# A change to a kernel

A Trainium2 kernel in raw Bass. Each change is traced through the code before it is run; then its result is given, and at the end why.

## The inputs

From the reference program:

~~~python
D_MODEL = 1024
BATCH = 1
SEQ = 1024
DEPTH = 2
RG_WIDTH = D_MODEL // 2
RG_BLOCKS = 8
RG_BLOCK = RG_WIDTH // RG_BLOCKS
CONV_WIDTH = 4
RG_C = 8.0
GLA_HEADS = 4
GLA_VDIM = D_MODEL // 2
GLA_KDIM = GLA_VDIM // 2
GLA_HK = GLA_KDIM // GLA_HEADS
GLA_HV = GLA_VDIM // GLA_HEADS
GLA_LOWRANK = 16
GLA_GATE_TAU = 16.0
GLA_CHUNK = 64
EVEN_IN = 2 * RG_WIDTH + 2 * GLA_KDIM + 2 * GLA_VDIM + GLA_LOWRANK
MIX_WIDTH = RG_WIDTH + GLA_VDIM
FOX_HEADS = 16
FOX_HD = D_MODEL // FOX_HEADS
FOX_BLOCK = 128
ODD_IN = 4 * D_MODEL + FOX_HEADS
D_FF = 4 * D_MODEL
N_EVEN = (DEPTH + 1) // 2
N_ODD = DEPTH // 2
ALPHA = (2 * DEPTH) ** 0.25
BETA = (8 * DEPTH) ** -0.25
LN_EPS = 1e-5
RMS_EPS = 1e-6
DEPTH_2 = 1
D_MIX = D_MODEL
D_A = D_MIX // 2
D_B = D_MIX - D_A
HEADS_A = 4
HEAD_DIM_A = D_A // HEADS_A
HEADS_B = 8
CHUNK = 128
CONV_B_WIDTH = 31
D_FF_2 = 2816
CONV_F_WIDTH = 3
D_IN = 2 * D_A + 2 * D_B
DEEPNORM_ALPHA = (2.0 * DEPTH_2) ** 0.25
_first_inputs = second_inputs
def setup_inputs(seed=0):
    out = dict(first_inputs(seed))
    for name, value in second_inputs(seed + 1).items():
        if name != "x":
            out[name + "_2"] = value
    return out
def setup_inputs(seed=0):
    import zlib
    import numpy as np
    out = dict(_drawn_inputs(seed))
    spreads = {}
    factors = {'ev_conv_b': 2.803,
     'ev_rg_ba': 44.453,
     'ev_rg_bx': 31.743,
     'ev_gla_w_up': 2.748,
     'ev_gla_b_up': 8.0,
     'ev_gla_norm_g': 6.141,
     'od_b_f': 32.28,
     'od_q_norm_g': 8.0,
     'od_k_norm_g': 8.0,
     'mlp_b1': 3.722,
     'mlp_b2': 2.675,
     'ln1_g_2': 2.69}
    for name, (base, spread) in spreads.items():
        noise = np.random.default_rng([zlib.crc32(name.encode()), seed]).standard_normal(out[name].shape)
        drawn = base * np.exp(spread * noise) if base else spread * noise
        out[name] = __import__('jax').numpy.asarray(drawn.astype(out[name].dtype))
    for name, factor in factors.items():
        out[name] = (out[name] * factor).astype(out[name].dtype)
    return out
~~~

## The kernel

This version passes the check below. Parts that the changes do not touch are left out, as marked.

~~~python
from contextlib import ExitStack, contextmanager
import numpy as np
import concourse.bass as bass
from concourse import mybir
F32 = mybir.dt.float32
F32R = mybir.dt.float32r
ALU = mybir.AluOpType
ACT = mybir.ActivationFunctionType
P = 128
D = 1024
SEQ = 1024
HALF = 512
# ... lines 13 to 89 left out
        self.after = {}
# ... lines 91 to 206 left out
def build(nc, A, out):
    ctx = ExitStack()
    with ctx:
        base = 16512
        end = nc.sbuf_usable_end
        def at(name, shape, offset, dt=F32):
            size = int(np.prod(shape[1:])) * 4
            assert offset + size <= end, (name, offset + size, end)
# ... lines 215 to 495 left out
        def _(pe):
# ... lines 497 to 680 left out
                    pe.wait_ge(S("mod_ready"), 5)
                up(0, 1)
                up(1, 1)
                t_u(n + 1, 0, 0, 1)
                up(2, 1)
                t_u(n + 1, 0, 2, 3)
                up(3, 1)
                t_u(n + 1, 0, 4, 5)
                down(BY_BLOCK[1][0:4], 1, True)
                t_u(n + 1, 0, 6, 7)
                down(BY_BLOCK[1][4:8], 1, False)
            h_ready = Tally(pe, S("h_ready"), 2)
            def even():
                ph, turn_w = PH["even"], [0]
                def tile():
                    turn_w[0] += 1
                    return w_tile(ph, turn_w[0] - 1)
                def first_x(k):
                    if k < 4:
                        t_u(0, 0, 4 + k)
                        if k == 3:
                            ada_columns(blocks(ADSS[1]), lambda i: slice(8 + i, 9 + i), 5)
                    else:
                        if k == 4:
                            pe.wait_ge(S("x_in1"), 16)
                        t_u(0, 1, k - 4)
                def first_y(k):
                    if k >= 4:
                        t_u(0, 1, k)
                def gate_row(k):
                    if k == 3:
                        pe.wait_ge(S("mod_ready"), 3)
                        t_gate(0)
                def gates(c):
                    for h in range(2):
                        pe.wait_ge(S("xc_ready"), 2 * c + h + 1)
                        pe.wait_ge(S("wg_in"), 64 * (c + 1))
                        for w in (WGA, WGX):
                            b = a_bank()
                            pe.matmul(bank(b), w[:, :], XC[:, half(h)], start=True, stop=True).then_inc(done, 1)
                def rows(c):
                    t = tile()
                    pe.wait_ge(S("m_ready"), c + 1)
                    out_rows([(t, MH, ML)])
                def mod_columns(r):
                    pe.wait_ge(S("t_free"), T_AT["g", 0, 1] + 1)
                    ada_columns(blocks(ADRS[r % 2]), lambda i: slice(8 * r - 8 + i, 8 * r - 7 + i))
                for c in range(4):
                    x, y = tile(), tile() if c else None
                    if c == 0:
                        u_item(x, 0, fresh=0, between=first_x)
                        y = tile()
                        u_item(y, 0, between=first_y)
                        u_item(x, 1, fresh=0)
                        u_item(y, 1)
                    else:
                        u_item(x, 0)
                        u_item(y, 0)
                        if c == 1:
                            ada_columns(blocks(ADRS[0]), lambda i: slice(16 + i, 17 + i), 5)
                        u_item(x, 1, between=gate_row if c == 1 else None)
                        u_item(y, 1)
                    gates(c)
                    if c:
                        rows(c - 1)
                    if c >= 2:
                        mod_columns(c - 1)
                t = tile()
                for h in range(2):
                    u_item(t, h, width=16)
                rows(3)
                for p in range(2):
                    if p == 0:
                        pe.wait_ge(S("wup_in"), 16)
                        a_free.wait_at(NA)
                    for h in range(2):
                        b = a_bank()
                        pe.matmul(bank(b), WUP[:, p * P:(p + 1) * P], ZL[:, half(h)],
                                  start=True, stop=True).then_inc(done, 1)
                    for i in range(2):
# ... lines 761 to 771 stand in the diff
                        for t in range(4):
                            mm = pe.transpose(PS[:, b * HALF + t * P:b * HALF + (t + 1) * P],
                                              B[4][:, (4 * g + t) * P:(4 * g + t + 1) * P], IDENT[:, :])
                        mm.then_inc(done, 1)
                    for hh in range(2):
                        r = slice(64 * hh, 64 * hh + 64)
                        for g in range(2):
                            b = d_bank()
                            for t in range(4):
                                c = slice((4 * g + t) * P, (4 * g + t + 1) * P)
                                mm = pe.matmul(PS[:, b * HALF + t * P:b * HALF + (t + 1) * P],
                                               B[3][r, c], B[5][r, c], start=(t == 0), stop=(t == 3),
                                               skip_group_check=True)
                            mm.then_inc(done, 1)
                    def states(t):
                        for e in range(2):
                            b = d_bank()
                            r = slice(64 * e, 64 * e + 64)
                            for i in range(2):
                                mm = pe.matmul(PS[:, b * HALF + i * 256:b * HALF + (i + 1) * 256],
                                               B[6][r, (t + i) * P:(t + i + 1) * P], VT[r, t + i, :],
                                               start=(i == 0), stop=(i == 1), skip_group_check=True)
                            mm.then_inc(done, 1)
                    def mixed(u):
                        hh, h = u % 2, u // 2
                        r = slice(64 * hh, 64 * hh + 64)
                        b = a_bank()
                        for t in range(4 * h, 4 * h + 4):
                            o = PS[:, b * HALF + (t % 4) * P:b * HALF + (t % 4 + 1) * P]
                            pe.matmul(o, VT[:, t, hh * P:(hh + 1) * P], ATT[:, hh, t, :],
                                      start=(t % 4 == 0), stop=False, skip_group_check=True)
                        for n in range(8 * h, 8 * h + 8):
                            o = PS[:, b * HALF + (n % 8) * 64:b * HALF + (n % 8 + 1) * 64]
                            mm = pe.matmul(o, STT_[r, n, :], B[5][r, n * 64:(n + 1) * 64],
                                           start=False, stop=(n % 8 == 7), skip_group_check=True)
                        mm.then_inc(done, 1)
                    def squares(u):
                        pe.wait_ge(S("gsq"), 4 * p + u + 1)
                        if 4 * p + u >= 2:
                            pe.wait_ge(S("gla_std"), 4 * p + u - 1)
                        pe.matmul(bank(6 + u % 2), ONES[:, :], GSQ[u % 2][:, :], start=True, stop=True)\
                            .then_inc(S("gla_sum"), 1)
                    a_free.wait_at(NA)
                    d_free.wait_at(ND - 4)
                    states(0)
                    states(2)
                    t = tile()
                    u_item(t, 0)
                    states(4)
                    u_item(t, 1)
                    states(6)
                    t = tile()
                    u_item(t, 0)
                    u_item(t, 1)
                    pe.wait_ge(S("mod_ready"), 4)
                    d_free.wait_at(ND)
                    mixed(0)
                    mixed(1)
                    squares(0)
                    mixed(2)
                    squares(1)
                    mixed(3)
                    squares(2)
                    squares(3)
                    out = [(tile(), GMH[hh], GML[hh]) for hh in range(2)]
                    pe.wait_ge(S("m_ready"), 4 + 4 * p + 2)
                    out_rows(out, (0,))
                    if p == 1:
                        pe.wait_ge(S("gla_std"), 8)
                        t_gate(1)
                    pe.wait_ge(S("m_ready"), 4 + 4 * p + 4)
                    out_rows(out, (1,))
            A_BANK = [5, 5, 6, 6, 5, 5, 6, 6, 5, 6, 5, 6, 5, 6, 5, 6]
            A_PREV = [-2, 0, -1, 2, 1, 4, 3, 6, 5, 7, 8, 9, 10, 11, 12, 13]
            WIDE = [sum(1 for j in range(i) if j % NT >= 4) for i in range(2 * NT * 8 + 1)]
            def odd(fresh):
                w0 = PH["odd"]["W"]
                a, af = S("od_a"), S("od_af")
                def odd_tile(name, p):
                    j = odd_at[name, p]
# ... lines 852 to 1206 left out
        def _(act):
# ... lines 1208 to 1265 left out
                    at_row += k
            for dst, src in rest[:10]:
                act.dma_start(dst, src).then_inc(S("prow_in"), 16)
            act.wait_ge(S("ct_done"), 1)
            act.activation(CS[:, :], bank(4, NK), ACT.Silu).then_inc(S("cs_ready"), 1)
            for dst, src in rest[10:]:
                act.dma_start(dst, src).then_inc(S("prow_in"), 16)
            act.wait_ge(S("consts"), 1)
            act.activation(IDENTR[:, :], IDENT[:, :], ACT.Copy).then_inc(S("ident_r"), 1)
            act.wait_ge(S("pv_done"), 1)
            chain.done(act.activation(PV[:, 0:n_ptile * P], PS[:, 6 * HALF:6 * HALF + n_ptile * P], ACT.Copy))
            act.sem_inc(S("pv_ready"), 1)
            lam, le, ll = pv("ev_rg_lam", 0, 4), vec("le", 4), vec("ll", 4)
            chain.done(act.activation(le, lam, ACT.Abs))
            chain.done(act.activation(le, le, ACT.Exp, scale=-1.0))
            act.activation(ll, le, ACT.Ln, bias=1.0).then_inc(S("lam_e"), 1)
            def even():
                go = Tally(act, S("gla_o"))
                def ev_bank(key):
                    gd.wait_at(EV_AT[key] + 1)
                    turn[0] += 1
                    return bank((turn[0] - 1) % NA)
                def issue(*js):
                    for j in js:
                        if j >= 3:
                            act.wait_ge(S("ada_step"), 2 * NK + j - 2)
                        r, k = j // NK, j % NK
                        src = A["ada_w"][0, 0 if r == 0 else 1].rearrange("(k p) m -> p k m", p=P)
                        m = 2 * D if r == 0 else (r - 1) * D
                        act.dma_start(ADR[j % 3][:, :], src[:, k, m:m + D]).then_inc(S(f"ada_in{j % 3}"), 16)
                def xr(c, h):
                    b = ev_bank(("x", c, h))
                    if c and h == 0:
                        act.wait_ge(S("xc_ready"), 2 * c)
                        act.wait_ge(S("rg_gx"), c)
                    act.activation(XR[:, 3 + h * HALF:3 + (h + 1) * HALF], b, ACT.Copy)
                    free(act.activation(XC[:, half(h)], b, ACT.Identity, bias=pv("ev_conv_b", c),
                                        scale=pv("ev_conv_w", 12 + c)))
                def yr(c, h):
                    b = ev_bank(("y", c, h))
                    free(act.activation(YG[c % 2][:, half(h)], b, ACT.Gelu_apprx_tanh))
                def gates(c):
                    if c == 0:
                        act.wait_ge(S("lam_ready"), 1)
                    else:
                        act.wait_ge(S("m_ready"), c)
                    for h in range(2):
                        free(act.activation(GR[:, half(h)], ev_bank(("ga", c, h)), ACT.Sigmoid, bias=pv("ev_rg_ba", c)))
                        free(act.activation(GI[:, half(h)], ev_bank(("gx", c, h)), ACT.Sigmoid, bias=pv("ev_rg_bx", c)))
                    mine.wait_at(0)
                    act.activation(AA[:, :], GR[:, :], ACT.Exp, scale=vec("lam8", 4)[:, c:c + 1])
                    chain.done(act.activation(TH[:, :], GR[:, :], ACT.Tanh, scale=vec("lam8n", 4)[:, c:c + 1]))
                    act.activation(HS[:, :], AA[:, :], ACT.Square).then_inc(S("rg_a"), 1)
                def root(c):
                    act.wait_ge(S("rg_th"), c + 1)
                    act.activation(TH[:, :], TH[:, :], ACT.Sqrt).then_inc(S("rg_a"), 1)
                def high(c):
                    if c:
                        gd.wait_at(EV_AT["r", c - 1, 15] + 1)
                    act.wait_ge(S("rg_hs"), c + 1)
                    act.activation(MH[:, :], HS[:, :], ACT.Copy).then_inc(S("rg_a"), 1)
                def scale_x(*ts):
                    for t in ts:
                        act.activation(X[:, t, :], X[:, t, :], ACT.Copy, scale=ALPHA_1).then_inc(S("x_ready"), 1)
                act.wait_ge(S("mod_ready"), 1)
                t_u(0, 0, 0, 1, 2, 3)
                act.wait_ge(S("mod_ready"), 2)
                t_u(0, 0, 4, 5, 6, 7)
                gate_blocks(0)
                issue(0, 1, 2)
                t_u(0, 1, 0, 1, 2, 3)
                xr(0, 0)
                t_u(0, 1, 4, 5, 6, 7)
                yr(0, 0)
                issue(3)
                xr(0, 1)
                issue(4)
                yr(0, 1)
                issue(5)
                gates(0)
# ... lines 1346 to 1376 stand in the diff
                        bu = pv("ev_gla_b_up", p)
                        act.activation(B[0][:, half(h)], b, ACT.Identity, bias=bu)
                        free(act.activation(B[2][:, half(h)], b, ACT.Abs, bias=bu))
                    mine.wait_at(0)
                    chain.done(act.activation(B[2][:, :], B[2][:, :], ACT.Exp, scale=-1.0))
                    act.activation(B[3][:, :], B[2][:, :], ACT.Ln, bias=1.0).then_inc(S("z_ready"), 1)
# ... lines 1383 to 1388 stand in the diff
                    act.activation(DEC[:, :], B[1][:, 63::64], ACT.Exp, scale=1 / 16)
                    act.activation(B[4][:, :], B[4][:, :], ACT.Exp, scale=1 / 16).then_inc(S("exps"), 1)
                    for t in range(NT):
                        free(act.activation(VT[:, t, :], ev_bank(("v", p, t))[:, 0:256], ACT.Copy))
                    act.wait_ge(S("qk_ready"), 3 * p + 3)
                    for i in range(2):
                        for h in range(2):
                            free(act.activation(B[2 + i][:, half(h)], ev_bank(("g", p, i, h)), ACT.Silu))
                    def square(u):
                        b = ev_bank(("o", p, u))
                        if u >= 2:
                            act.wait_ge(S("m_ready"), 4 + 4 * p + u - 1)
                        act.activation(OO[u % 2][:, :], b, ACT.Copy)
                        act.activation(GSQ[u % 2][:, :], b, ACT.Square).then_inc(S("gsq"), 1)
                        act.wait_ge(S("gsq"), 4 * p + u + 1)
                        act.sem_inc(S("a_free"), 1)
                        mine.skip()
                    def root_o(u):
                        act.wait_ge(S("gla_sum"), 4 * p + u + 1)
                        act.activation(GRS[:, :], bank(6 + u % 2), ACT.Sqrt, bias=EPSR[:, :], scale=1.0 / P)\
                            .then_inc(S("gla_std"), 1)
                    def high_o(u):
                        go.take()
                        act.activation(GMH[u % 2][:, half(u // 2)], OO[u % 2][:, :], ACT.Copy).then_inc(S("gmh"), 1)
                    square(0)
                    square(1)
                    root_o(0)
                    high_o(0)
                    square(2)
                    root_o(1)
                    high_o(1)
                    square(3)
                    root_o(2)
                    high_o(2)
                    root_o(3)
                    high_o(3)
                    if p == 1:
                        t_gate(1)
                gd.skip(len(EV_ITEMS))
                block_stds(0)
                t_u(1, 0, *range(NK))
            h_done = Tally(act, S("h_ready"))
            def mlp(l):
                n = 1 + 2 * l
                def relu(it, h, i):
                    b = a_bank()
                    h_done.take()
                    settle()
                    r = SQ[i % 2]
                    b1 = PV[:, bass.ds(it * 4 + (pcol["mlp_b1"] + 32 * l + i), 1)]
                    free(act.activation(r[:, :], b, ACT.Relu, bias=b1))
                    mine.wait_at(0)
                    act.activation(HH[:, i, :], r[:, :], ACT.Square)
                    act.activation(r[:, :], r[:, :], ACT.Square).then_inc(S("hh_ready"), 1)
                block_stds(1)
                relu(0, 0, 0)
                t_rows(n, 0, 1)
                relu(0, 0, 1)
                t_rows(n, 2, 3)
                relu(0, 0, 2)
                t_u(n, 1, 0, 1)
                relu(0, 0, 3)
                t_u(n, 1, 2, 3)
                t_u(n, 1, 4, 5, 6, 7)
                gd.skip(8)
                act.wait_ge(S("u_ready1"), NK * (n + 1))
                for i in range(4):
                    relu(0, 1, i)
                gd.skip(8)
                if l == 0:
                    act.wait_ge(S("x_res"), res_dve(1))
                    act.wait_ge(S("x_ready"), res_pool(1))
                pairs = [(gd, 24), (mine, 8), (h_done, 8)] + ([(ada_step, 16)] if l == 0 else [])
                with rounds(act, 6, *pairs) as it:
                    for h in range(2):
                        for i in range(4):
                            for k in (2 * i, 2 * i + 1) if l == 0 else ():
                                if k < 2:
                                    ada_step.wait_at(0)
                                else:
# ... lines 1469 to 1491 left out
            def odd():
# ... lines 1493 to 1506 left out
                def evict(p, u):
# ... lines 1508 to 1511 left out
                    if u >= 8:
                        if p == 1 and u == 8:
                            act.wait_ge(S("x_res"), res_dve(2))
                            act.wait_ge(S("x_ready"), res_pool(2))
# ... lines 1516 to 1635 left out
            def spatial():
# ... lines 1637 to 1716 left out
                act.wait_ge(S("x_ready"), res_pool(4))
# ... lines 1718 to 1801 left out
        def _(dve):
# ... lines 1803 to 1864 left out
            def x_ready(n, h):
                if n == 0:
                    dve.wait_ge(S("x_ready"), NT)
                    return
                if h == 0:
                    dve.wait_ge(S("x_res"), res_dve(n))
                dve.wait_ge(S("x_ready"), res_pool(n) - (0 if h else 4))
# ... lines 1872 to 1935 left out
            dve.tensor_scalar(vec("lam8n", 4), ll, -8.0, None, ALU.mult).then_inc(S("lam_ready"), 1)
            first_modulation(1)
            def even():
                steps = [0]
                def ada(count):
                    for _ in range(count):
                        j = steps[0]
                        steps[0] += 1
                        r, k = j // NK, j % NK
                        ada_in[j % 3].take(16)
                        if (r, k) == (3, 0):
                            dve.wait_ge(S("ada_done"), 4)
                        ada_add(ADRS[r % 2][:, :], ADR[j % 3][:, :], k)
                def conv(c, h):
                    af.wait_at(EV_A["x", c, h] + 1)
                    xc = XC[:, half(h)]
                    for k in range(2, -1, -1):
                        ins = dve.scalar_tensor_tensor(out=xc, in0=XR[:, k + h * HALF:k + h * HALF + HALF],
                                                       scalar=pv("ev_conv_w", 4 * k + c), in1=xc,
                                                       op0=ALU.mult, op1=ALU.add)
                        if k:
                            chain.done(ins)
                        else:
                            ins.then_inc(S("xc_ready"), 1)
                def lru_gates(c):
                    dve.wait_ge(S("rg_a"), 3 * c + 1)
                    dve.scalar_tensor_tensor(out=TH[:, :], in0=HS[:, :], scalar=1.0, in1=TH[:, :],
                                             op0=ALU.add, op1=ALU.mult).then_inc(S("rg_th"), 1)
                    af.wait_at(EV_A["gx", c, 1] + 1)
                    dve.wait_ge(S("xc_ready"), 2 * c + 2)
                    dve.tensor_tensor(GI[:, :], GI[:, :], XC[:, :], ALU.mult).then_inc(S("rg_gx"), 1)
                def lru(c):
                    dve.wait_ge(S("rg_a"), 3 * c + 2)
                    dve.wait_ge(S("rg_gx"), c + 1)
                    chain.done(dve.tensor_tensor(GI[:, :], GI[:, :], TH[:, :], ALU.mult))
                    chain.done(dve.tensor_tensor_scan(HS[:, :], AA[:, :], GI[:, :], 0.0, ALU.mult, ALU.add))
                    af.wait_at(EV_A["y", c, 1] + 1)
                    dve.tensor_tensor(HS[:, :], HS[:, :], YG[c % 2][:, :], ALU.mult).then_inc(S("rg_hs"), 1)
                def low(c):
                    dve.wait_ge(S("rg_a"), 3 * c + 3)
                    dve.tensor_tensor(ML[:, :], HS[:, :], MH[:, :].bitcast(F32), ALU.subtract)\
                        .then_inc(S("m_ready"), 1)
                def rows(c):
                    gd.wait_at(EV_AT["r", c, 0])
                    ev_add("r", c, BY_BLOCK[0] + BY_BLOCK[1])
                def ev_bank(key):
                    gd.wait_at(EV_AT[key] + 1)
                    turn[0] += 1
                    return bank(NA + (turn[0] - 1) % ND)
                def ev_add(m, c, order, first=0, between=None):
                    for i, (tb, mh) in enumerate(order):
                        b = ev_bank((m, c, first + i))
                        x = X[:, tb, half(mh)]
                        free(dve.tensor_tensor(x, b, x, ALU.add))
                        if between is not None:
                            between(i)
                def row_stats(i):
                    if i % 2:
                        mine.wait_at(0)
                        for e in range(2):
                            ins = dve.bn_stats(BST8[:, i // 2, 6 * e:6 * e + 6], X[:, i // 2, half(e)])
                        if i == 7:
                            chain.done(ins)
                ul(0, 0, 4, 5, 6, 7)
                ul(0, 1, 0, 1, 2)
                ada(1)
                ul(0, 1, 3, 4)
                ada(1)
                ul(0, 1, 5, 6)
                ada(1)
                ul(0, 1, 7)
                dve.wait_ge(S("bf_in"), 16 * 5)
                ts(QKG[:, 0:1], QKG[:, 0:1], 0.125, None, ALU.mult)
                conv(0, 0)
                ada(1)
                conv(0, 1)
                ada(2)
                lru_gates(0)
                ada(2)
                lru(0)
                dve.wait_ge(S("ada_done"), 3)
# ... lines 2017 to 2035 stand in the diff
                chain.done(dve.memset(CHM[:, ::GLA_CHUNK], 0.0))
                for p in range(2):
                    dve.wait_ge(S("z_ready"), p + 1)
                    chain.done(dve.scalar_tensor_tensor(out=B[0][:, :], in0=B[0][:, :], scalar=0.0, in1=B[3][:, :],
                                                        op0=ALU.min, op1=ALU.subtract))
                    for h in range(2):
                        chain.done(dve.tensor_tensor_scan(B[1][:, half(h)], CHM[:, :], B[0][:, half(h)], 0.0,
                                                          ALU.mult, ALU.add))
                    v16 = lambda t: t[:, :].rearrange("p (n s) -> p n s", s=GLA_CHUNK)
# ... lines 2045 to 2050 stand in the diff
                        ln_vectors(1, 1, ALPHA_1, pv("mlp_b2", 0, NK), 1)
                    exps.take()
                    af.wait_at(EV_A["k", p, 1] + 1)
                    dve.tensor_tensor(B[5][:, :], B[5][:, :], B[2][:, :], ALU.mult).then_inc(S("qk_ready"), 1)
                    dve.tensor_tensor(B[3][:, :], B[6][:, :], B[3][:, :], ALU.mult).then_inc(S("qk_ready"), 1)
                    dve.tensor_tensor(B[4][:, :], B[6][:, :], B[4][:, :], ALU.mult).then_inc(S("qk_ready"), 1)
                    for g in range(2):
                        free(dve.tensor_copy(B[6][:, half(g)], ev_bank(("t", p, g))))
                    for hh in range(2):
                        for g in range(2):
                            b = ev_bank(("s", p, hh, g))
                            free(dve.tensor_tensor(ATT[:, hh, 4 * g:4 * g + 4, :],
                                                   b.rearrange("p (t c) -> p t c", t=4),
                                                   MASKG[:, :].unsqueeze(1).broadcast_to([P, 4, P]), ALU.mult))
                    chain.done(dve.memset(STT_[:, 0, :], 0.0))
                    for q in range(4):
                        banks = (ev_bank(("st", p, 2 * q)), ev_bank(("st", p, 2 * q + 1)))
                        for i in range(4):
                            n = 4 * q + i
                            if n == 15:
                                dve.sem_inc(S("d_free"), 1)
                                mine.skip()
                                break
                            for hh in range(2):
                                r = slice(64 * hh, 64 * hh + 64)
                                ins = dve.scalar_tensor_tensor(
                                    out=STT_[r, n + 1, :], in0=STT_[r, n, :], scalar=DEC[r, n:n + 1],
                                    in1=banks[i % 2][r, (i // 2) * 256 + hh * P:(i // 2) * 256 + (hh + 1) * P],
                                    op0=ALU.mult, op1=ALU.add)
                            if i < 2:
                                chain.done(ins)
                            else:
                                free(ins)
                                mine.wait_at(0)
                    for u in range(4):
                        hh, h = u % 2, u // 2
                        dve.wait_ge(S("gsq"), 4 * p + u + 1)
                        gst.take()
                        chain.done(dve.reciprocal(GRS[:, :], GRS[:, :]))
                        chain.done(dve.scalar_tensor_tensor(out=OO[hh][:, :], in0=OO[hh][:, :],
                                                            scalar=pv("ev_gla_norm_g", 2 * p + hh),
                                                            in1=B[2 + hh][:, half(h)], op0=ALU.mult, op1=ALU.mult))
                        dve.tensor_tensor(OO[hh][:, :], OO[hh][:, :], GRS[:, :], ALU.mult).then_inc(S("gla_o"), 1)
                        gmh.take()
                        dve.tensor_tensor(GML[hh][:, half(h)], OO[hh][:, :], GMH[hh][:, half(h)].bitcast(F32),
                                          ALU.subtract).then_inc(S("m_ready"), 1)
                    if p == 0:
                        ev_add("R", p, BY_BLOCK[0] + BY_BLOCK[1])
                ev_add("R", 1, BY_BLOCK[0], 0, row_stats)
                for tb in range(4):
                    ins = dve.bn_aggr(MV8[:, tb, :], BST8[:, tb, :])
                ins.then_inc(S("nv"), 1)
                ev_add("R", 1, BY_BLOCK[1][0:2], 8)
                xhat(0)
                ev_add("R", 1, BY_BLOCK[1][2:8], 10)
                gd.skip(len(EV_ITEMS))
                af.skip(len(EV_A))
                stats(4, 5, 6, 7)
                ul(1, 0, *range(NK))
            hh_ready = Tally(dve, S("hh_ready"))
            def mlp(l):
                n = 1 + 2 * l
                ada = [(ada_in[0], 128), (ada_in[1], 128), (ada_step, 16)] if l == 0 else []
                def low(i):
                    hh_ready.take()
                    dve.tensor_tensor(HL[:, i, :], SQ[i % 2][:, :], HH[:, i, :].bitcast(F32),
                                      ALU.subtract).then_inc(S("h_ready"), 1)
                def ada_steps(j, ks):
                    for k in ks:
                        ada_in[k % 2].take(16)
                        ada_add(ADMS[:, j, :], ADM[k % 2][:, :], k)
                xhat(1)
                gd.skip(4)
                low(0)
                resid(n, 0)
                low(1)
                resid(n, 1)
                low(2)
                resid(n, 2)
                ul(n, 1, 0, 1)
# ... lines 2131 to 2133 left out
                x_ready(n, 0)
# ... lines 2135 to 2141 left out
                x_ready(n, 1)
                add_x(BY_COLUMN[1])
                with rounds(dve, 6, (gd, 24), (mine, 16), (hh_ready, 8), *ada) as it:
# ... lines 2145 to 2183 left out
            def odd():
# ... lines 2185 to 2244 left out
                def out_unit(p, i, banks=(7,)):
# ... lines 2246 to 2248 left out
                    if i % 8 == 0 and p == 0:
                        x_ready(2, h)
# ... lines 2251 to 2303 left out
            def spatial():
# ... lines 2305 to 2419 left out
                x_ready(4, 0)
                x_ready(4, 1)
# ... lines 2422 to 2449 left out
            def ffn():
# ... lines 2451 to 2500 left out
                x_ready(5, 0)
                with rounds(dve, D_FF2 // 256 - 1, (gd, 24), (conv, 8), (mine, 16), (af, 8), (silu, 4), (fh, 4),
# ... lines 2503 to 2506 left out
                    x_ready(5, 1)
# ... lines 2508 to 2528 left out
        def _(sp):
            xin = A["x"].rearrange("a (t p) d -> p (a t) d", p=P)
            ada = A["ada_w"][0, 0].rearrange("(k p) m -> p k m", p=P)
            def first_columns(g):
                for k in range(NK):
                    src = ada[:, k, 0:2 * D].rearrange("p (a b c) -> p a b c", a=2, b=2)[:, :, g, :]
# ... lines 2535 to 2588 left out
        def _(pool):
# ... lines 2590 to 2607 left out
            def resid(n, first=None, count=NT):
                pool.wait_ge(S("t_free"), T_AT["x", n, 3] + 1)
                first = RES_DVE[n] if first is None else first
                for t in range(first, min(first + count, NT)):
# ... lines 2612 to 2615 left out
                    pool.tensor_tensor(x, x, XB[n][:, :], ALU.add).then_inc(S("x_ready"), 1)
# ... lines 2617 to 2697 left out
~~~

## The check

Each version is built for the chip and then run in the instruction-level simulator with its race detector on. The run must end, and the outputs must be finite and agree with the reference within bounds. A version can fail by a data race, a semaphore race, a deadlock, NaN or inf, wrong values, a read of memory that it has not written, or a refusal by the build. The simulator fills memory that was never written with NaN and refuses most reads of bytes that still belong to an earlier tile. The race detector takes semaphore waits and drains, with what follows from them, as order. Queue order serves between TensorE's matmuls and transposes, except in the row-tile case below; on another engine it does not order a compute instruction's write after an earlier compute instruction's read, whatever the distance. It also counts as data races, when nothing orders them, two engines on one PSUM bank and 32-partition quadrant, reads included; two matmuls from different row tiles of one tiling mode into one bank and quadrant; and two Pool instructions in which different Q7 cores both read or both write the same 16 partitions, the cores being counted from each operand's start partition. A wait on an engine's compute instruction covers its earlier compute instructions. Most reads of SBUF or PSUM bytes last written under another tensor's name are refused, padding included.

## Change 1, to the kernel above

~~~diff
--- before.py
+++ after.py
@@ -761,11 +761,11 @@
                         t = tile()
                         for h in range(2):
                             u_item(t, h)
-                        if p == i == 0:
-                            mod_columns(3)
                     ta, tb = tile(), tile()
                     for t in range(NT):
                         token_item(ta, tb, t)
+                        if p == 0 and t == 3:
+                            mod_columns(3)
                     pe.wait_ge(S("qk_ready"), 3 * p + 3)
                     for g in range(2):
                         b = d_bank()
@@ -1346,31 +1346,32 @@
                 issue(6, 7)
                 scale_x(0, 1, 2, 3)
                 root(0)
-                issue(8)
-                scale_x(4, 5, 6, 7)
-                issue(9, 10)
-                for c, late, wide, end in ((1, (11, 12), (13, 14, 15, 16), (17,)), (2, (18, 19), (20, 21, 22, 23), (24,)),
-                                           (3, (25, 26), (27, 28, 29), (30,))):
+                issue(8, 9, 10)
+                for c in range(1, 4):
+                    j = 6 * c + 5
                     gate_blocks(c)
                     xr(c, 0)
+                    high(c - 1)
                     yr(c, 0)
-                    high(c - 1)
+                    if c == 1:
+                        scale_x(4, 5)
+                    issue(j, j + 1)
                     xr(c, 1)
+                    issue(j + 2)
                     if c == 1:
                         t_gate(0)
+                        scale_x(6, 7)
                     yr(c, 1)
-                    issue(*late)
+                    issue(j + 3, j + 4)
                     gates(c)
-                    issue(*wide)
                     root(c)
-                    issue(*end)
+                    issue(j + 5)
                 act.wait_ge(S("xc_ready"), 8)
                 for h in range(2):
                     free(act.activation(ZL[:, half(h)], ev_bank(("z", h))[0:16], ACT.Copy))
                 high(3)
                 act.wait_ge(S("rg_gx"), 4)
                 act.wait_ge(S("m_ready"), 4)
-                issue(31)
                 for p in range(2):
                     for h in range(2):
                         b = ev_bank(("zu", p, h))
@@ -1383,6 +1384,8 @@
                     for m, t, s in (("q", B[5], 0.125), ("k", B[6], 1.0)):
                         for h in range(2):
                             free(act.activation(t[:, half(h)], ev_bank((m, p, h)), ACT.Copy, scale=s))
+                        if p == 0 and m == "q":
+                            issue(29, 30, 31)
                     act.wait_ge(S("gl"), p + 1)
                     act.activation(B[2][:, :], B[1][:, :], ACT.Exp, scale=1 / 16)
                     act.activation(B[3][:, :], B[1][:, :], ACT.Exp, scale=-1 / 16)
@@ -2017,19 +2020,19 @@
                 modulation(0, bank(5)[:, 16:24], 16, 24)
                 dve.sem_inc(S("mod_ready"), 1)
                 x_ready(0, 0)
-                for c, a, b in ((1, 2, 4), (2, 2, 4), (3, 2, 3)):
+                for c in range(1, 4):
                     conv(c, 0)
                     low(c - 1)
-                    ada(a)
+                    ada(3)
                     conv(c, 1)
-                    ada(b)
+                    ada(2)
                     rows(c - 1)
                     lru_gates(c)
                     ada(1)
                     lru(c)
                 low(3)
                 rows(3)
-                ada(4)
+                ada(3)
                 exps, gmh = Tally(dve, S("exps")), Tally(dve, S("gmh"))
                 gst = Tally(dve, S("gla_std"))
                 chain.done(dve.memset(CHM[:, :], 1.0))
@@ -2045,6 +2048,7 @@
                     last = v16(B[1])[:, :, 63:64].broadcast_to([P, 16, GLA_CHUNK])
                     dve.tensor_tensor(v16(B[4]), last, v16(B[1]), ALU.subtract).then_inc(S("gl"), 1)
                     if p == 0:
+                        ada(3)
                         dve.wait_ge(S("ada_done"), 6)
                         modulation(1, bank(7)[:, 0:24])
                         dve.sem_inc(S("mod_ready"), 1)
~~~

### Trace

1. The diff, hunk by hunk.
   - PE, `even()` tail: `mod_columns(3)` moves from after the p = 0, i = 0 tile to after `token_item` t = 3. It touches ADRS[1], a PSUM column block, t_free and ada_done.
   - ACT, early and c loop: `issue(8)`, `scale_x(4, 5, 6, 7)`, `issue(9, 10)` and the tuple-driven issues become `issue(8, 9, 10)` and j = 6c + 5. `high(c - 1)` moves ahead of `yr(c, 0)`. `scale_x` is split into (4, 5) and (6, 7) inside c = 1. It touches ADR[0..2], ada_in0..2, ada_step, X, x_ready and MH.
   - ACT, after `m_ready` 4: `issue(31)` is removed.
   - ACT, p = 0, m = "q": `issue(29, 30, 31)` is added.
   - DVE c loop: `ada` counts become 3, 2, 1 for each c, and `ada(4)` becomes `ada(3)`.
   - DVE, p = 0 after `gl`: `ada(3)` is added.

2. Coverage of the steps. ACT issues 0..7 as before, then 8, 9, 10. With j = 11, c = 1 gives 11, 12, 13, 14, 15, 16. With j = 17, c = 2 gives 17..22. With j = 23, c = 3 gives 23..28. The last three are 29, 30, 31. Every j from 0 to 31 comes once and in order. DVE takes 1+1+1 in the `ul` section, then 1, 2 and 2 around `conv(0, *)` and `lru_gates(0)`, which is 8. Three trips of 6 make 26, `ada(3)` makes 29, and the last `ada(3)` makes 32. The totals agree.

3. Slot reuse in ADR[j % 3]. `issue` has `act.wait_ge(S("ada_step"), 2 * NK + j - 2)`. With NK = 8, j = 3 waits for 17, one step past the 16 of the first modulations. So issue j waits until step j - 3 has been taken, which is the previous user of slot j % 3. No overwrite of a slot still being read follows from the new order.

4. Does each issue come at a point where DVE can still supply step j - 3? For 8, 9, 10 the waits are 22, 23, 24, steps 5, 6, 7. DVE takes steps 4 and 5 after `conv(0, 1)`, then `lru_gates(0)`, then `ada(2)` for 6 and 7, all before `lru(0)`. `lru_gates(0)` needs rg_a 1 and the gate evictions, which ACT does in `gates(0)`. ACT's `root(0)` waits `rg_th` 1, which `lru_gates(0)` gives. So `issue(8, 9, 10)` gets through, with ada_step at 24.

5. ACT at c = 1, in order: `gate_blocks(1)`, `xr(1, 0)`, `high(0)`, `yr(1, 0)`, `scale_x(4, 5)`, then `issue(11, 12)`. `xr(1, 0)` waits xc_ready 2 and rg_gx 1, both given by DVE before `lru(0)` ends. `high(0)` waits `rg_hs` 1, the last instruction of `lru(0)`. That needs rg_a 2 from `root(0)`, already issued. The move of `high` adds no wait on anything later. `issue(11)` then waits ada_step >= 16 + 11 - 2 = 25, the ninth step of this phase, which is step 8.

6. Where does DVE take step 8? After `lru(0)` the DVE order is `dve.wait_ge(S("ada_done"), 3)`, `modulation(0, ...)`, `dve.sem_inc(S("mod_ready"), 1)`, `x_ready(0, 0)`, then the c loop. The hunk's first context lines are lines 2017 to 2019, so no `ada` stands between. Step 8 is the first of `ada(3)` in trip c = 1, after `conv(1, 0)` and `low(0)`. All of it stands behind `x_ready(0, 0)`.

7. What does `x_ready(0, 0)` need? The helper for n = 0 is `dve.wait_ge(S("x_ready"), NT)` and return. The eight token blocks make this 8, matching the eight increments of `scale_x`, one per tile: `act.activation(X[:, t, :], ..., scale=ALPHA_1).then_inc(S("x_ready"), 1)`. ACT has done tiles 0..3 before `root(0)` and tiles 4, 5 before `issue(11, 12)`. The value is 6. Tiles 6 and 7 come from `scale_x(6, 7)`, which stands after `issue(11, 12)`, `xr(1, 1)`, `issue(13)` and `t_gate(0)`.

8. Is there a cycle? ACT at `issue(11)` waits for ada_step 25. DVE can reach 25 only by passing `x_ready(0, 0)`, which needs x_ready 8. ACT can reach 8 only by passing `issue(11)`. ada_step stands at 24 and x_ready at 6.

9. Could something else raise x_ready? The printed Pool source is `resid(n)`, which increments it after `pool.wait_ge(S("t_free"), T_AT["x", n, 3] + 1)`. Those are the row transposes of a later residual. The ACT code has `t_rows(n, ...)` only after `even()`, as in `mlp`, with n = 1 + 2l. The printed waits subtract nothing for Pool at n = 0, and NT equals the ACT count. No Pool increment can arrive here. Could something else raise ada_step? The base 2 * NK and the exact slot guard of step 3 make it one increment per DVE step, and `ada_add` is the printed step body; its own lines are left out. An outside increment would break that guard.

10. Could the wait be passed out of order? The Trainium skill's PSUM page says the ScalarE and VectorE queues are strict FIFO. The `act.wait_ge` before the DMA holds the later `scale_x(6, 7)` on ACT, and the DVE wait holds `conv(1, 0)`. Neither engine can step over its wait. The earlier code had `scale_x(4, 5, 6, 7)` before `issue(9, 10)`, so x_ready reached 8 with only step 5 required by `issue(8)`.

11. Remaining places, as if the cycle were absent. DVE step 24, (r, k) = (3, 0), waits ada_done 4. It falls in c = 3 after `conv(3, 1)`, and PE's `mod_columns(1)` at c = 2 needs only steps through 15, taken in c = 2's `ada(3)` (steps 14, 15, 16). That closes. `mod_columns(2)` needs through step 23, the first of c = 3's `ada(2)`, placed ahead of DVE `rows(2)`. That closes too.

12. The tail. `issue(29, 30, 31)` waits for steps 26, 27, 28, which DVE takes in `ada(3)` after `rows(3)` and before its `z_ready` wait. `gl` is incremented before the last `ada(3)`, so ACT's `gl` wait does not depend on steps 29..31. PE's `mod_columns(3)` after token 3 needs step 31, whose load ACT has issued before its k copies. Token evictions on ACT need `gl` only. No second cycle shows in the printed lines. The bodies of `ada_columns` and `token_item` are left out, so their banks cannot be tested here.

13. Weighing. The cycle of steps 5 to 9 lies early, involves only ACT and DVE, and is fixed by program order and exact counts: ada_step 24 against 25, x_ready 6 against 8. It holds on every schedule, ahead of the moved `mod_columns(3)`. The forecast is a deadlock at ACT's `issue(11)` and DVE's `x_ready(0, 0)`.

Verdict before the run: it deadlocks (chance of passing: 3 in 100).

### Result

The version deadlocked.

~~~text
DeadlockException: Deadlock detected!
simulate(): machine quiescent with 6 timeline(s) still parked — deadlock:
  Core 0: DVE waits for PL, PL waits for ACT, ACT waits for DVE.
  The program has branches, so an instruction said to be still to come may never run.
  Core 0: DVE is stuck at I-17872 (EventSemaphore, just before kernel.py:1956): x_ready (Sem169) is 6 and must be >= 8. PL I-23578 (TensorTensor, kernel.py:2620) would add 1, but comes 124 instructions after I-23332, where PL is stuck; 27 more instructions would add to it.
  Core 0: PL is stuck at I-23332 (TensorTensor, kernel.py:2654): t_free (Sem124) is 16 and must be >= 18. ACT I-14847 (Activation, kernel.py:1248) would add 1, but comes 5 instructions after I-14838, where ACT is stuck; 129 more instructions would add to it.
  Core 0: ACT is stuck at I-14838 (DMACopy, kernel.py:1295): ada_step (Sem159) is 24 and must be >= 25. DVE I-17881 (TensorScalarPtr, kernel.py:1824) would add 1, but comes 5 instructions after I-17872, where DVE is stuck; 39 more instructions would add to it.
  Core 0: PE is stuck at I-585 (EventSemaphore, just before kernel.py:720): xc_ready (Sem120) is 2 and must be >= 3. DVE I-17877 (TensorScalarPtr, kernel.py:1956) would add 1, but comes 3 instructions after I-17872, where DVE is stuck; 5 more instructions would add to it.
  Core 0: SP is stuck at I-22726 (EventSemaphore, just before kernel.py:2578): w_ready (Sem100) is 4 and must be >= 5. PL I-23337 (TensorTensor, kernel.py:2659) would add 1, but comes 3 instructions after I-23332, where PL is stuck; 141 more instructions would add to it.
~~~

## Trying a fix

Step 8 of the trace found this cycle: ACT's DMA wants ada_step 25 and finds 24, DVE wants x_ready 8 and finds 6. A repair must place `scale_x(6, 7)` ahead of `issue(j, j + 1)`; joining it to `scale_x(4, 5)` keeps the rest of the change.

~~~diff
--- before.py
+++ after.py
@@ -1355,5 +1355,5 @@
                     yr(c, 0)
                     if c == 1:
-                        scale_x(4, 5)
+                        scale_x(4, 5, 6, 7)
                     issue(j, j + 1)
                     xr(c, 1)
@@ -1361,5 +1361,4 @@
                     if c == 1:
                         t_gate(0)
-                        scale_x(6, 7)
                     yr(c, 1)
                     issue(j + 3, j + 4)
~~~

With all eight tiles scaled before `issue(11, 12)`, x_ready reaches 8, DVE enters trip 1 and takes steps 8 and 9. The scales need no wait, and their total stays eight. Later issues find their steps taken in order. The remaining risk is a fault that the deadlock hid, chiefly at the moved `mod_columns(3)`, whose bank accesses rest on left-out lines; a pass still looks likely. Chance of passing: 84 in 100.

The patched version failed with a data race.

~~~text
RaceCondition: Single-core race (core 0)
WRITE(ADR0_141) without proper synchronization with prior op READ(CHM_162) which is DVE instruction #201, but this WRITE is only synchronized with DVE instructions through #195. The current op is SDMA packets on HWDGE queue of Activation (qActDynamicHW) engines 0,1,2,3,4,5,6,7,8,9,10,11,12,13,14,15 (#77 on engine 0).
Prior Instruction I-18162 : DVE TensorScalarPtr wait:S[dve_chain]>=48 out=[dt.float32@B1_154_set+512:[[1024, 128], [1, 512]]] in=[dt.float32@CHM_162_set:[[512, 128], [1, 512]], 0, dt.float32@B0_153_set+512:[[1024, 128], [1, 512]]] op0=AluOpType.mult reverse0=False op1=AluOpType.add reverse1=False apply_transpose=False is_tensor_scalar_addr=False is_scalar_tensor_tensor=True is_tensor_tensor_scan=True negate_second_output=False  update:S[dve_chain]++1
[cut]
~~~

### A second try, on top of the first

The first fault is gone: the run passes the former deadlock and shows a race that it hid. The message, cut at its end, has a DMA on ACT's queue write ADR0 while DVE #201, the second scan of p = 0, reads CHM, so the two share bytes. The write is likely `issue(30)`, as 30 % 3 = 0; it waits for ada_step 2 * 8 + 28 = 44, step 27. DVE then takes step 28, fills CHM and scans, so the load may land on CHM, which p = 1 needs too. The change's `ada(3)` after `gl` set this off: formerly `ada(4)` finished all steps first. A repair must end steps 29 to 31 before the memset. `ada(6)` there does so, and `issue(29, 30, 31)` may stay after the q evictions.

~~~diff
--- before.py
+++ after.py
@@ -2032,5 +2032,5 @@
                 low(3)
                 rows(3)
-                ada(3)
+                ada(6)
                 exps, gmh = Tally(dve, S("exps")), Tally(dve, S("gmh"))
                 gst = Tally(dve, S("gla_std"))
@@ -2048,5 +2048,4 @@
                     dve.tensor_tensor(v16(B[4]), last, v16(B[1]), ALU.subtract).then_inc(S("gl"), 1)
                     if p == 0:
-                        ada(3)
                         dve.wait_ge(S("ada_done"), 6)
                         modulation(1, bank(7)[:, 0:24])
~~~

DVE now consumes all 32 loads before the CHM memset, so no load can land on CHM. ACT reaches `issue(29, 30, 31)` without needing `gl`, and its waits end at step 28, so no cycle arises. The memset after the last reads matches the earlier order. The main risk is the moved `mod_columns(3)`: ADRS[1] or its PSUM bank may overlap what the first tokens' evictions use, which left-out lines decide. Chance of passing: 77 in 100.

The patched version passed the check.

The run confirms that both faults are gone and that the moved `mod_columns(3)` passes; the patched version was not run on a chip. The patch cures both, and gives up the late `ada(3)` and the split of `scale_x`. "A repair must end steps 29 to 31 before the memset" says too much: the message shows only ADR0, step 30's slot, sharing bytes, and refilling CHM after ordered loads was untested. "A repair must place `scale_x(6, 7)` ahead of `issue(j, j + 1)`" also says too much: by the printed lines, DVE's `x_ready(0, 0)` could instead move behind the `ada(3)` of trip c = 1, ahead of `rows(0)`, where DVE first adds to X.

## Why change 1 failed

The rule comes from the code's counts: a wait may not stand ahead of work on which its own release depends. Before the change `scale_x(4, 5, 6, 7)` stood ahead of every issue that needs a step of trip c = 1. On a chip (not run) the same waits would hang: the debugging page lists an unsatisfiable set of semaphore waits as a cause.

The second rule: where a load buffer shares bytes with a later tensor, each load of the buffer and its read must be ordered before that tensor is filled, or after the last use of what was filled. A slot guard orders a load after the slot's previous user and what comes before that user, not after anything later.

The trace in hindsight. Steps 5 to 8 decided the deadlock, with the right cause. Step 12 is false where it says "Token evictions on ACT need `gl` only": `ev_bank(("v", p, t))` also does `gd.wait_at(EV_AT[key] + 1)`, so they need PE's token items too. Step 9 relied on left-out lines for `ada_add`; the message bears it out. The trace missed the second fault: step 3 tested ADR reuse against the slot's previous user alone, and step 12 tested the tail for cycles, not for bytes shared with CHM. The deadlock hid that race until the first try.

To carry over. When an engine's increments are split and some are moved behind a wait, as `scale_x(6, 7)` behind `issue(11)`, check whether the engine that must satisfy that wait first waits for the full count of those increments. When a load, or the step that reads it, is moved later, check also which tensor takes over its buffer's bytes.
